# A change to a kernel

A Trainium2 kernel in raw Bass. Each change is traced through the code before it is run; then its result is given, and at the end why.

## The inputs

From the reference program:

~~~python
D_MODEL = 1024
BATCH = 1
SEQ = 1024
DEPTH = 1
CHUNK = 64
RET_HEADS = 8
RET_DQK = 64
RET_DV = 128
SB_HEADS = 8
SB_DH = 64
SB_BLOCK = 128
D_FF = 4 * D_MODEL
ROPE_BASE = 10000.0
EPS = 1e-6
RET_QK = RET_HEADS * RET_DQK
RET_V = RET_HEADS * RET_DV
SB_W = SB_HEADS * SB_DH
IN_SPLITS = (RET_QK, RET_QK, RET_V, RET_V, SB_W, SB_W, SB_W, D_MODEL, D_MODEL)
D_IN = 2 * RET_QK + 2 * RET_V + 3 * SB_W + 2 * D_MODEL
kernel_name = "hybrid_retention_stickbreaking_block"
_drawn_inputs = setup_inputs
def setup_inputs(seed: int = 0) -> dict:
    key = jax.random.key(seed)
    ks = jax.random.split(key, 18)
    nrm = jax.random.normal
    f32 = jnp.float32
    x = nrm(ks[0], (BATCH, SEQ, D_MODEL), f32)
    c = nrm(ks[1], (BATCH, D_MODEL), f32)
    offset = jax.random.randint(ks[2], (BATCH, 1), 0, 256, dtype=jnp.int32) * CHUNK
    positions = (offset + jnp.arange(SEQ, dtype=jnp.int32)[None, :]).astype(jnp.int32)
    ada_w = nrm(ks[3], (DEPTH, D_MODEL, 6 * D_MODEL), f32) * D_MODEL ** -0.5
    ada_b = 0.01 * nrm(ks[4], (DEPTH, 6 * D_MODEL), f32)
    pre_mix_g = 1.0 + 0.02 * nrm(ks[5], (DEPTH, D_MODEL), f32)
    post_mix_g = 1.0 + 0.02 * nrm(ks[6], (DEPTH, D_MODEL), f32)
    pre_ffn_g = 1.0 + 0.02 * nrm(ks[7], (DEPTH, D_MODEL), f32)
    post_ffn_g = 1.0 + 0.02 * nrm(ks[8], (DEPTH, D_MODEL), f32)
    w_in = nrm(ks[9], (DEPTH, D_MODEL, D_IN), f32) * D_MODEL ** -0.5
    ret_gn_g = 1.0 + 0.02 * nrm(ks[10], (DEPTH, RET_V), f32)
    w_ret_branch = nrm(ks[11], (DEPTH, RET_V, D_MODEL), f32) * RET_V ** -0.5
    w_sb_branch = nrm(ks[12], (DEPTH, SB_W, D_MODEL), f32) * SB_W ** -0.5
    w_out = nrm(ks[13], (DEPTH, D_MODEL, D_MODEL), f32) * D_MODEL ** -0.5
    w_ff1 = nrm(ks[14], (DEPTH, D_MODEL, D_FF), f32) * D_MODEL ** -0.5
    w_ff2 = nrm(ks[15], (DEPTH, D_FF, D_MODEL), f32) * D_FF ** -0.5
    return {"x": x, "c": c, "positions": positions, "ada_w": ada_w, "ada_b": ada_b,
            "pre_mix_g": pre_mix_g, "post_mix_g": post_mix_g, "pre_ffn_g": pre_ffn_g,
            "post_ffn_g": post_ffn_g, "w_in": w_in, "ret_gn_g": ret_gn_g,
            "w_ret_branch": w_ret_branch, "w_sb_branch": w_sb_branch, "w_out": w_out,
            "w_ff1": w_ff1, "w_ff2": w_ff2}
def setup_inputs(seed=0):
    import zlib
    import numpy as np
    out = dict(_drawn_inputs(seed))
    spreads = {}
    factors = {'ada_b': 3.199,
     'pre_mix_g': 3.441,
     'post_mix_g': 4.805,
     'pre_ffn_g': 53.121,
     'post_ffn_g': 81.11,
     'ret_gn_g': 60.729}
    for name, (base, spread) in spreads.items():
        noise = np.random.default_rng([zlib.crc32(name.encode()), seed]).standard_normal(out[name].shape)
        drawn = base * np.exp(spread * noise) if base else spread * noise
        out[name] = __import__('jax').numpy.asarray(drawn.astype(out[name].dtype))
    for name, factor in factors.items():
        out[name] = (out[name] * factor).astype(out[name].dtype)
    return out
~~~

## The kernel

This version passes the check below. Parts that the changes do not touch are left out, as marked.

~~~python
import math
from contextlib import ExitStack
import numpy as np
import concourse.bass as bass
from concourse import mybir
P = 128
D = 1024
S = 1024
T = S // P
KC = D // P
HALF = 512
CHUNK = 64
RET_HEADS, RET_DK, RET_DV = 8, 64, 128
SB_DH = 64
EPS = 1e-6
IN_SPLITS = (512, 512, 1024, 1024, 512, 512, 512, D, D)
PIECE = 2048
RAW = PIECE // 2
# ... lines 19 to 42 stand in the diff
EA_RET = EA_GATE + 8 * GATE_G
EA_MERGE = EA_RET + 8 * RET_G
EA_OUT = EA_MERGE
EA_FF = EA_OUT + OUT_TILES * OUT_G
EV_GATE = 0
EV_RET = EV_GATE + 8 * GATE_G
EV_MERGE = EV_RET + 12 * RET_G
ADA_V = 8
RAW_STICK = 0
RAW_STICK_IT = 6
# ... lines 53 to 63 stand in the diff
FIRST_UNIT = tuple(k for k, u in enumerate(UNITS) if u[3])
LAST_UNIT = tuple(k for k, u in enumerate(UNITS) if u[1] == 0)
STICK_TILE = ([("q", 0, 0), ("k", 0, 0)] +
              [("v", 0, t) for t in range(4)] + [("q", 0, 1), ("k", 0, 1), ("v", 0, 4), ("v", 0, 5), ("q", 1, 0), ("v", 0, 6), ("k", 1, 0), ("v", 0, 7)] +
# ... lines 68 to 87 left out
TT = ((0, 0), (1, 0), (0, 1), (1, 1))
# ... lines 89 to 101 left out
Q_WSLOT = (0, 1, 2, 3, 0, 1, 2)
# ... lines 103 to 107 left out
LAST_T = (4, 5, 6, 7, 0, 1, 2, 3)
SUM_SLOT = tuple((p + 1) % 3 for p in range(8))
T_ORDER = {P5: 1, P6: 2, P4: 3, P7: 4}
T_ORDER_1 = {P6: 1, P4: 2, P5: 3, P7: 4}
def w_tiles(g):
    return TL_W - 8 + FF2_TILES * (g - FF_PLAIN)
def w_unit(g):
    return FF_UNITS * FF_PLAIN + W_UNITS * (g - FF_PLAIN)
RX, RY, RZ = 6, 0, 2
RET_PROD = (((0, 0), None, 0, RX, True), (None, 2, 1, RY, True), ((4, 0), None, 2, RZ, True), (None, 0, 0, RX, False),
            (None, 1, 3, RX, False), ((4, 1), None, 1, RZ, True), (None, 3, 2, RY, False))
RET_SLOT = ((0, 1, 2, 3), (1, 2, 0, 3), (2, 0, 3, 1), (0, 3, 2, 1))
SUM_USE = (2, 0, 1, 3)
RING_X, RING_A, RING_B = range(3)
SUM_SLOTS = ((RING_X, RING_A, RING_B, RING_X), (RING_A, RING_B, RING_X, RING_A), (RING_B, RING_X, RING_A, RING_B), (RING_X, RING_A, RING_X, RING_A))
RING_AT = (((2, 6), (0, 4)), ((6, 6), (4, 4)), ((6, 6), (4, 4)), ((6, 6), None))
def sum_turn(g, j):
    return sum(row.count(SUM_SLOTS[g][j]) for row in SUM_SLOTS[:g]) + SUM_SLOTS[g][:j + 1].count(SUM_SLOTS[g][j])
B11, B21, B12, B22, BGA, BGB = range(6)
A_P1, A_P2, A_P6, A_P7, A_P5, A_P4, A_P3 = range(7)
V11, V12, V22, V21 = range(4)
A_STREAM = (0, 1, 3, 2)
A_PLACE = {V11: (4, 6), V12: (5, 9), V22: (8, 0), V21: (1, 2)}
A_U2 = (3, 7)
A_SOURCE = {A_P6: A_U2, A_P7: A_PLACE[V12], A_P5: A_PLACE[V11], A_P4: A_PLACE[V21], A_P3: A_PLACE[V22]}
A_SUMMED = {A_P6: (2, 4), A_P7: (5, 6), A_P5: (1, 3), A_P4: (7, 8), A_P3: (5, 6)}
A_RAW, A_SUM, A_PHI, A_WHI, A_WLO = (2 * RET_G, 5 * RET_G), 4 * RET_G, 2 * RET_G, 7 * RET_G, 9 * RET_G
# ... lines 135 to 140 stand in the diff
SUM_STORE = {f + n: (k, pair) for k, f in enumerate(SUM_FIRST) for n, pair in ((5, 0), (8, 1))}
class Steps:
    def __init__(self, eng, sem):
        self.eng, self.sem, self.n, self.add = eng, sem, 0, None
# ... lines 145 to 149 left out
        self.add, self.first, self.per = it * per, self.n, per
    def leave(self, turns):
        assert self.n - self.first == self.per, (self.n - self.first, self.per)
        self.n, self.add = self.first + turns * self.per, None
def build_block(nc, x, wstream, ada, ada_rows, smalls, pos, ident, maskd, dprime, adab, postg, out, m1_dram, mods, x2_dram, ops, aops):
# ... lines 155 to 158 left out
    with ctx:
        def sem(name):
            return ctx.enter_context(nc.semaphore(name))
        def sb(name, shape, dt, c=ctx):
            return c.enter_context(nc.sbuf_tensor(name, shape, dt))
# ... lines 164 to 178 left out
        with ExitStack() as c:
            a_hi = sb("a_hi", [P, KC, S], f32r, c)
            a_lo = sb("a_lo", [P, KC, S], f32r, c)
        with ExitStack() as c:
            ah_f = sb("ah_f", [P, KC, S], f32, c)
            al_f = sb("al_f", [P, KC, S], f32, c)
        with ExitStack() as c:
            ada_s = sb("ada_s", [P, 2 * ADA_V + 4, D], f32, c)
        with ExitStack() as c:
            hid = sb("hid", [P, 4, S], f32, c)
            w2 = sb("w2", [P, 4, RAW], f32, c)
            gtg2 = sb("gtg2", [P, D], f32, c)
            hs = sb("hs", [P, 2, HALF], f32, c)
            with ExitStack() as c2:
                f_hi = sb("f_hi", [P, 3, 2, HALF], f32r, c2)
                f_lo = sb("f_lo", [P, 3, 2, HALF], f32r, c2)
# ... lines 195 to 200 stand in the diff
            sb("start_gap", [P, 4 * D], f32, c)
            sq = sb("sq", [P, D], f32, c)
            ang = sb("ang", [P, T, 32], f32, c)
            angk = sb("angk", [P, T, 32], f32, c)
# ... lines 205 to 235 left out
        with ExitStack() as c:
            r_hi = sb("r_hi", [P, KC, S], f32r, c)
            r_lo = sb("r_lo", [P, KC, S], f32r, c)
            with ExitStack() as c2:
# ... lines 240 to 245 left out
                wide = sb("wide", [P, 2, HALF], f32, c2)
                dp = sb("dp", [P, 2, 2, P], f32, c2)
            with ExitStack() as c2:
                m1 = sb("m1", [P, KC, S], f32, c2)
# ... lines 250 to 253 left out
        with ExitStack() as c:
            rh_f = sb("rh_f", [P, KC, S], f32, c)
            rl_f = sb("rl_f", [P, KC, S], f32, c)
# ... lines 257 to 261 left out
        w_hi4, w_lo4 = (w[:, :, :].rearrange("p a (b n) -> p (a b) n", b=2) for w in (w_hi, w_lo))
# ... lines 263 to 266 left out
        def sum_parts(k, n):
            slot, cols = SUM_SLOT[2 * k + n // 2], slice(n % 2 * HALF, (n % 2 + 1) * HALF)
# ... lines 269 to 272 left out
        gtg1 = rh_f[:, 0:2, HALF:S]
        x_hi, x_lo = rh_f[:, 2:8, HALF:S], rl_f[:, :, HALF:S]
# ... lines 275 to 280 left out
        def halves(ap):
            return ap.rearrange("p (a n) -> p a n", a=2)
        gT = qkT[:, :, :].rearrange("p (h a) n -> p h (a n)", h=2)
        ps = ctx.enter_context(nc.psum_tensor("ps", [P, 8, HALF], f32))
# ... lines 285 to 288 left out
        kv_bank = ps[:, 7, 0:2 * RET_DV]
        def chunk_bank(u):
            return ps[:, 2 + u % 4 if u < 8 else 4 + (u - 8) % 3, :]
        def ada_at(n):
            return n if n < ADA_V else n + 4
        def x_slot(i):
            return xs[:, (i + 4) % T, :]
        def a_slot(n, h):
# ... lines 297 to 302 stand in the diff
            return px[0:1, (0, 2, 0, 0)[v] + hv, :]
        def tile_bank(n):
            return ps[:, n, :] if n < 2 else ps[:, 3, :] if n % 2 == 0 else ps[:, 7, :]
        def z_bank(x, w):
            return ps[:, x % 3, 0:w]
# ... lines 308 to 310 left out
        w_split, stick_whi, out_whi = sem("w_split"), sem("stick_whi"), sem("out_whi")
        gemm_done = sem("gemm_done")
        ev_act, ev_dve = sem("ev_act"), sem("ev_dve")
# ... lines 314 to 324 left out
        m1_out, m1_in, cols_in, cols_ready = sem("m1_out"), sem("m1_in"), sem("cols_in"), sem("cols_ready")
        dp_in, rot_done, qk_tr, qkT_ready = [sem("dp_in0"), sem("dp_in1")], sem("rot_done"), sem("qk_tr"), sem("qkT_ready")
        as_val, as_hi, as_out = sem("as_val"), sem("as_hi"), sem("as_out")
        ret_raw, rr_in = [sem("ret_raw0"), sem("ret_raw1")], [sem("rr_in_x"), sem("rr_in_a"), sem("rr_in_b")]
        ret_val, r_wsum, r_wph, r_whi, r_wlo, rot_part = sem("ret_val"), sem("r_wsum"), sem("r_wph"), sem("r_whi"), sem("r_wlo"), sem("rot_part")
# ... lines 330 to 332 left out
        sig_done, r_tr, r_gated, r_hi_done, r_lo_done = (
            sem("sig_done"), sem("r_tr"), sem("r_gated"), sem("r_hi_done"), sem("r_lo_done"))
        ar_val = [sem("ar_val0"), sem("ar_val1")]
        ar_mm, ar_copy, ar_add, ar_sig = sem("ar_mm"), sem("ar_copy"), sem("ar_add"), sem("ar_sig")
        gl_mm, mix_hi, mix_lo = sem("gl_mm"), sem("mix_hi"), sem("mix_lo")
        rows_in, gtg_ready, x_in = sem("rows_in"), sem("gtg_ready"), [sem("x_in_lo"), sem("x_in_hi"), sem("x_in_last")]
# ... lines 339 to 350 left out
        def _(sp):
# ... lines 352 to 355 left out
            xv = x.rearrange("(t p) d -> p t d", p=P)
# ... lines 357 to 439 left out
            def a_sums(o, slot, *after):
                sp.wait_ge(*after)
                for part, a in enumerate((a_hi, a_lo)):
                    dst = extra[:, part, :, :] if slot == 0 else a[:, 4:8, 0:HALF]
                    sp.dma_start(dst.bitcast(f32), aops[o, :, part, :, :]).then_inc(rr_in[slot], 16)
            sp.wait_ge(r_wlo, 9 * RET_G)
            a_value(A_P1, V11, gemm_done, TL_MERGE - 4)
            sp.wait_ge(o_done, 8 * RET_G)
# ... lines 448 to 456 left out
            sp.wait_ge(r_tr, 4 * RET_G)
            a_load(V22, 1, ar_val[1])
            sp.wait_ge(r_gated, 4 * RET_G)
            sp.wait_ge(r_wsum, A_SUM + 1)
            a_load(V21, 0, ret_raw[0])
            a_load(V21, 1, ret_raw[0])
# ... lines 463 to 469 stand in the diff
                         (w_split, 4 * n + 2 * slot - 2))
            def unit(g, j):
                return wstream[ds(2 * PC_FF + 8 * g + j, 1), :, :].rearrange("a p n -> (a p) n")
            def ff_second(g, b, after):
                sp.wait_ge(*after)
# ... lines 475 to 480 left out
            sp.dma_start(xb[:, 3, :], x.rearrange("(t p) d -> p t d", p=P)[:, 7, :]).then_inc(x_in[2], 16)
# ... lines 482 to 550 left out
        def _(pool):
            def piece(n, use, slot, free):
                if free is not None:
                    pool.wait_ge(gemm_done, free)
                for h in range(2):
                    part = slice(h * RAW, (h + 1) * RAW)
                    pool.wait_ge(raw_full[h], 16 * use)
                    nc.gpsimd.tensor_tensor(w_hi[:, slot, part], raw[:, h, :], zero[:, 0:1].broadcast_to([P, RAW]), ALU.add).then_inc(w_split, 1)
                    pool.wait_ge(w_split, 4 * n + 2 * h + 1)
                    nc.gpsimd.tensor_tensor(w_lo[:, slot, part], raw[:, h, :], w_hi[:, slot, part].bitcast(f32),
                                            ALU.subtract).then_inc(w_split, 1)
# ... lines 562 to 582 left out
            for g in range(RET_G):
# ... lines 584 to 607 left out
                pool.wait_ge(r_wsum, 4 * g + 3)
# ... lines 609 to 611 left out
                pool.wait_ge(r_wsum, 4 * g + 4)
                ret_low(s3, raw[:, 0, :])
                ret_low(s1, w_val[:, s1, :], r_whi, 7 * g + 4)
                pool.wait_ge(ret_raw[1], 16 * (5 * g + 4))
                ret_low(s2, raw[:, 1, :], r_whi, 7 * g + 5)
                pool.wait_ge(ret_raw[0], 16 * (2 * g + 2))
                ret_low(s0, raw[:, 0, :], r_whi, 7 * g + 6)
                pool.wait_ge(ret_raw[1], 16 * (5 * g + 5))
                ret_low(s3, raw[:, 1, :], r_whi, 7 * g + 7)
            def a_low(n, h, value):
                slot = a_slot(n, h)
                nc.gpsimd.tensor_tensor(w_lo4[:, slot, :], value, w_hi4[:, slot, :].bitcast(f32), ALU.subtract).then_inc(r_wlo, 1)
            for n in (A_P1, A_P2):
                for h in range(2):
                    pool.wait_ge(ar_val[h], 16 * (n + 1))
                    nc.gpsimd.tensor_tensor(w_hi4[:, a_slot(n, h), :], w_val[:, a_slot(n, h), :], zero[:, 0:1].broadcast_to([P, RAW]), ALU.add).then_inc(r_wph, 1)
                    pool.wait_ge(r_wph, A_PHI + 2 * n + h + 1)
                    a_low(n, h, w_val[:, a_slot(n, h), :])
            for n in (A_P6, A_P7, A_P5, A_P4, A_P3):
# ... lines 631 to 642 stand in the diff
                    pool.wait_ge(out_whi, 2 * (j - 5) + h + 1)
                    nc.gpsimd.tensor_tensor(w_lo[:, j % 2, part], raw[:, h, :], w_hi[:, j % 2, part].bitcast(f32),
                                            ALU.subtract).then_inc(w_split, 2)
            def add(out_, in0, in1, op):
                return nc.gpsimd.tensor_tensor(out_, in0, in1, op)
            def low(g, u, slot, src):
                pool.wait_ge(ff_whi, FF_UNITS * g + u + 1)
                add(w_lo4[:, slot, :], src, w_hi4[:, slot, :].bitcast(f32), ALU.subtract).then_inc(ff_wlo, 1)
# ... lines 651 to 767 left out
        def _(pe):
# ... lines 769 to 777 left out
            def piece_T(n, slot, xh, xl, free, bank=lambda j: pg[:, j % 4, :], chunks=KC, cols=256, order=TT, after=None):
                pe.wait_ge(w_split, 4 * n + 4)
                for j, (m, th) in enumerate(order):
                    if free(j) is not None:
                        pe.wait_ge(*free(j))
                    tile(bank(j),
                         lambda k: tuple(w[:, slot, k * cols + m * P:k * cols + (m + 1) * P] for w in (w_hi, w_lo)),
                         lambda k: (xh[:, k, th * HALF:(th + 1) * HALF], xl[:, k, th * HALF:(th + 1) * HALF]),
                         chunks)
                    if after:
                        after(j)
# ... lines 789 to 841 left out
            def passes(outp, hi, lo, r_hi_, r_lo_, start, stop, skip=False):
                nc.tensor.matmul(outp, hi, r_hi_, start=start, stop=False, skip_group_check=skip)
                nc.tensor.matmul(outp, hi, r_lo_, start=False, stop=False, skip_group_check=skip)
                return nc.tensor.matmul(outp, lo, r_hi_, start=False, stop=stop, skip_group_check=skip)
# ... lines 846 to 1083 left out
            for n in range(7):
                start = n in (A_P1, A_P2, A_P5, A_P4)
                if n in (A_P6, A_P7):
                    pe.wait_ge(rr_in[n - A_P6], 32 * 7)
                if n in (A_P5, A_P3):
                    pe.wait_ge(rr_in[0 if n == A_P5 else 1], 32 * 8)
                for m in range(4):
                    h, out_ = m // 2, ps[:, A_BANKS[n][m], :]
                    if m % 2 == 0:
                        pe.wait_ge(r_wlo, A_WLO + 2 * n + h + 1)
                    if a_free(n, m) is not None:
                        pe.wait_ge(*a_free(n, m))
                    for k in range(4):
                        wh, wl = (w[:, a_slot(n, h), k * 256 + m % 2 * P:k * 256 + (m % 2 + 1) * P] for w in (w_hi4, w_lo4))
                        last = passes(out_, wh, wl, *a_operand(n, k), start and k == 0, k == 3, not start)
                    last.then_inc(ar_mm, 1)
# ... lines 1100 to 1109 stand in the diff
                if u >= 4:
                    pe.wait_ge(n2_split, 2 * (u - 3))
                for q in range(4):
                    src = xb[:, q, c * P:(c + 1) * P] if th else x_lo[:, 2 * q + c // 4, (c % 4) * P:(c % 4 + 1) * P]
                    last = nc.tensor.transpose(px[:, u % 4, q * P:(q + 1) * P], src, id_f[:, :])
# ... lines 1115 to 1128 stand in the diff
                return tuple(w[:, slot, c * HALF:(c + 1) * HALF] for w in (w_hi4, w_lo4))
            def hidden_half(slot, c, t):
                return tuple(f[:, slot, c, t * P:(t + 1) * P] for f in (f_hi, f_lo))
            def ff_hidden(g, order):
                for j, (c, th) in enumerate(order):
                    pe.wait_ge(ff_wlo, FF_UNITS * g + c + 1)
                    if j >= 4 or isinstance(g, int) and g == 0:
                        pe.wait_ge(ev_act, EA_FF + 8 * g + j - 3)
# ... lines 1137 to 1174 left out
            def hidden_product(g, q, banks, start, free):
# ... lines 1176 to 1178 left out
                for m in range(2):
                    pe.wait_ge(*free(m))
                    for k in range(4):
                        wh, wl = (w[:, Q_WSLOT[q], k * 256 + m * P:k * 256 + (m + 1) * P] for w in (w_hi4, w_lo4))
# ... lines 1183 to 1238 left out
        def _(act):
# ... lines 1240 to 1438 left out
            def a_high(n, h):
                act.wait_ge(r_wsum, A_SUM + A_SUMMED[n][h])
                if h == 0:
                    act.wait_ge(ar_mm, 4 * (n - 1))
                nc.scalar.activation(w_hi4[:, a_slot(n, h), :], a_place(A_SOURCE[n][h]), ACT.Copy).then_inc(r_whi, 1)
            def a_copy(n, c, th):
                for m in range(4):
                    act.wait_ge(ar_mm, 4 if n == A_P1 else 4 * n + m + 1)
                    nc.scalar.activation(gated(c + m, th), ps[:, A_X[m], :], ACT.Copy).then_inc(ar_copy, 1)
            def a_sigmoid(q):
                fh, th = A_QUAD[q]
                for m in range(4):
                    act.wait_ge(ar_add, 4 * q + m + 1)
                    nc.scalar.activation(gated(4 * fh + m, th), gated(4 * fh + m, th), ACT.Sigmoid).then_inc(ar_sig, 1)
# ... lines 1453 to 1457 left out
            a_copy(A_P6, 4, 0)
            a_high(A_P5, 0)
            a_high(A_P5, 1)
            a_sigmoid(0)
            a_copy(A_P7, 0, 1)
# ... lines 1463 to 1484 stand in the diff
                nc.scalar.activation(root, mean, ACT.Sqrt, bias=tiny[:, 91:92]).then_inc(sem, 1)
            def square_y(t):
                act.wait_ge(ev_act, EA_OUT + (16 if t < 4 else 29 + t - 4))
                root_mean_square(y[:, t, :], tiny[:, t:t + 1], tiny[:, 16 + t:17 + t], y_root)
# ... lines 1489 to 1497 left out
            def out_high(j, h):
                act.wait_ge(raw_full[h], 16 * (RAW_OUT // 2 + j + 1))
                act.wait_ge(gemm_done, TL_OUT + OUT_TILES * (j - 1))
                nc.scalar.activation(w_hi[:, j % 2, h * RAW:(h + 1) * RAW], raw[:, h, :], ACT.Copy).then_inc(out_whi, 1)
            def ff_high(c):
                act.wait_ge(raw_full[c % 2], 16 * (RAW_FF // 2 + c // 2 + 1))
                act.wait_ge(gemm_done, TL_FF - 4 if c < 2 else TL_FF)
                nc.scalar.activation(w_hi4[:, c, :], raw[:, c % 2, :], ACT.Copy).then_inc(ff_whi, 1)
            act.wait_ge(cols_ready, 1)
            for e in range(OUT_TILES * OUT_G):
# ... lines 1508 to 1515 stand in the diff
                    for t in range(4, 7):
                        act.dma_start(x_hi[:, 2 * t - 8:2 * t - 6, :], halves(xv[:, t, :])).then_inc(x_in[1], 16)
                if 0 <= idx < 4:
# ... lines 1519 to 1554 left out
            def sums_high(k):
                for n, ready in enumerate((5, 6, 6, 8)):
                    hi, _, value = sum_parts(k, n)
# ... lines 1558 to 1725 left out
        def _(dve):
# ... lines 1727 to 1909 left out
            def ret_group(g, sub, it):
# ... lines 1911 to 1996 left out
                def low(u):
                    th, h = divmod(u, 2)
                    cols = slice(th * HALF, (th + 1) * HALF)
                    dve.wait_ge(r_hi_done, 4 * g + u + 1)
                    hi, lo = (t[:, ds(2 * g + h, 1), cols].rearrange("p a n -> p (a n)") for t in (r_hi, r_lo))
                    V.tensor_tensor(lo, wide[:, u % 2, :], hi.bitcast(f32), ALU.subtract).then_inc(r_lo_done, 1)
                dve.wait_ge(m1_out, 32)
                for u in range(4):
                    th, h = divmod(u, 2)
                    dve.wait_ge(r_tr, 4 * g + u + 1)
                    if u == 0:
                        dve.wait_ge(ev_dve, ev + 12)
                    if u >= 2:
                        dve.wait_ge(r_lo_done, 4 * g + u - 1)
                    V.tensor_tensor(wide[:, u % 2, :], px[:, u % 2, :], gT[:, h, th * HALF:(th + 1) * HALF], ALU.mult).then_inc(r_gated, 1)
# ... lines 2012 to 2014 left out
                dve.wait_ge(r_lo_done, 4 * g + 4)
# ... lines 2016 to 2020 left out
            def a_difference(out_, in0, in1):
                V.tensor_tensor(a_place(out_), a_place(in0), a_place(in1), ALU.subtract).then_inc(r_wsum, 1)
            def a_add(q, m):
                fh, th = A_QUAD[q]
                dst = gated(4 * fh + m, th)
                n = (A_P2, A_P5, A_P4, A_P3)[q]
# ... lines 2027 to 2049 stand in the diff
            V.tensor_tensor(shift2[:, :], shift2[:, :], sm[:, C_ADAB + 24:C_ADAB + 32], ALU.add).then_inc(cols_ready, 1)
            (v11a, v11b), (v12a, v12b), (v22a, v22b), (v21a, v21b) = (A_PLACE[v] for v in (V11, V12, V22, V21))
            dve.wait_ge(ret_raw[0], 16 * (A_RAW[0] + 3))
            a_difference(v11a, v12a, v11a)
            dve.wait_ge(r_wsum, A_SUM + 1)
            dve.wait_ge(r_gated, 4 * RET_G)
            a_difference(A_U2[0], v22a, v11a)
            dve.wait_ge(ret_raw[1], 16 * (A_RAW[1] + 2))
            a_difference(v11b, v12b, v11b)
            dve.wait_ge(ar_val[1], 48)
            dve.wait_ge(r_wsum, A_SUM + 3)
            dve.wait_ge(r_lo_done, 4 * RET_G)
# ... lines 2062 to 2064 left out
            a_add(0, 0)
            a_add(0, 1)
            dve.wait_ge(ret_raw[0], 16 * (A_RAW[0] + 5))
            dve.wait_ge(r_wsum, A_SUM + 4)
            a_difference(v21a, A_U2[0], v21a)
# ... lines 2070 to 2084 stand in the diff
            dve.wait_ge(gtg_ready, 1)
            def x_tile(t):
                return x_lo[:, 2 * t:2 * t + 2, :] if t < 4 else x_hi[:, 2 * t - 8:2 * t - 6, :] if t < 7 else halves(xb[:, 3, :])
            def add_y(t):
# ... lines 2089 to 2091 left out
                if t in (0, 4, 7):
                    dve.wait_ge(*{0: (x_in[0], 64), 4: (x_in[1], 48), 7: (x_in[2], 16)}[t])
                V.tensor_tensor(halves(y[:, t, :]), halves(y[:, t, :]), x_tile(t), ALU.add).then_inc(x2_ready, 1)
            def norm_x2(t):
# ... lines 2096 to 2100 left out
                V.tensor_scalar(halves(xb[:, t - 4, :]) if t >= 4 else x_tile(t), halves(y[:, t, :]),
                                tiny[:, 40 + t:41 + t], None, ALU.mult).then_inc(n2_x, 1)
            def split_h2(u):
                th, c = divmod(u, KC)
                cols = slice(th * HALF, (th + 1) * HALF)
                dve.wait_ge(n2_sc, u + 1)
                V.tensor_copy(r_hi[:, c, cols], px[:, u % 4, :]).then_inc(n2_split, 1)
# ... lines 2108 to 2132 left out
            def times_gain(d):
                cols, t = slice(d * HALF, (d + 1) * HALF), LAST_T[-1]
# ... lines 2135 to 2307 left out
            def ff_last(g):
# ... lines 2309 to 2315 left out
                for n in range(16):
                    t, d = LAST_T[n // 2], n % 2
                    dst = y[:, t, d * HALF:(d + 1) * HALF]
# ... lines 2319 to 2333 left out
def weight_pieces(w_in, w_ret, w_sb, w_out, w_ff1, w_ff2):
    at = dict(zip(("qr", "kr", "vr", "gr", "qs", "ks", "vs", "ar", "as"), np.cumsum((0,) + IN_SPLITS[:-1])))
    def tall(w, *cols):
        block = np.concatenate([w[:, a:a + n] for a, n in cols], axis=1)
        return block.reshape(KC, P, 256).transpose(1, 0, 2).reshape(P, PIECE)
    def flat(w, row, col):
        return w[row:row + HALF, col:col + HALF].reshape(4, P, HALF).transpose(1, 0, 2).reshape(P, PIECE)
    ps = []
    for g in range(STICK_G):
        a, b = 256 * g, 256 * g + 128
        ps += [tall(w_in, (at["qs"] + a, 128), (at["ks"] + a, 128)), tall(w_in, (at["vs"] + a, 256)),
# ... lines 2345 to 2352 stand in the diff
            units = [w_ff1[:, a:a + P].reshape(KC, P, P).transpose(1, 0, 2).reshape(P, RAW) for a in range(512 * g, 512 * g + 512, P)]
        else:
            units = [w_ff1[k:k + HALF, a:a + 256].reshape(4, P, 256).transpose(1, 0, 2).reshape(P, RAW)
                     for k in (0, HALF) for a in (512 * g, 512 * g + 256)]
        units += [w_ff2[a:a + 256, d:d + HALF].reshape(2, P, HALF).transpose(1, 0, 2).reshape(P, RAW)
                  for a in (512 * g, 512 * g + 256) for d in (0, HALF)]
        ps += [np.concatenate(units[j:j + 2], axis=1) for j in range(0, 8, 2)]
# ... lines 2360 to 2369 stand in the diff
def decay_tables():
    lg = np.log1p(-(2.0 ** (-5.0 - np.arange(RET_HEADS))))
    n = np.arange(P)
    row = np.exp((n[:, None] + 1) * lg[None, :])
# ... lines 2374 to 2382 left out
def kernel(x, c, positions, ada_w, ada_b, pre_mix_g, post_mix_g, pre_ffn_g, post_ffn_g,
# ... lines 2384 to 2387 left out
    cols = lambda v: np.asarray(v).reshape(-1, P).T
# ... lines 2389 to 2411 left out
    args = [nc.dram_tensor(k, v.shape, mybir.dt.from_np(v.dtype), kind="ExternalInput").ap() for k, v in ins.items()]
    args.append(nc.dram_tensor("out", (S, D), mybir.dt.float32, kind="ExternalOutput").ap())
    for name, shape in (("m1_dram", (P, KC, S)), ("mods", (4, D)), ("x2_dram", (P, T, D)), ("ops", (7, P, 2, 4, HALF)),
                        ("aops", (4, P, 2, 4, HALF))):
        args.append(nc.dram_tensor(name, shape, mybir.dt.float32).ap())
# ... lines 2417 to 2419 left out
~~~

## The check

Each version is built for the chip and then run in the instruction-level simulator with its race detector on. The run must end, and the outputs must be finite and agree with the reference within bounds. A version can fail by a data race, a semaphore race, a deadlock, NaN or inf, wrong values, a read of memory that it has not written, or a refusal by the build. The simulator fills memory that was never written with NaN and refuses most reads of bytes that still belong to an earlier tile.

## Change 1, to the kernel above

~~~diff
--- before.py
+++ after.py
@@ -19,24 +19,23 @@
 STICK_G, STICK_TILES = 2, 16
 GATE_G, GATE_TILES = 2, 16
 RET_G, RET_TILES = 4, 18
-MERGE_G, MERGE_TILES = 4, 4
-MERGE_ORDER = (2, 3, 0, 1)
 OUT_G, OUT_TILES = 8, 4
 FF_G, FF_TILES = 8, 36
 FF_UNITS, FF_PRODS, FF_EVS = 11, 7, 32
 PC_STICK = 0
 PC_GATE = PC_STICK + 3 * STICK_G
 PC_MERGE = PC_GATE + 3 * GATE_G
-PC_OUT = PC_MERGE + MERGE_G
+PC_OUT = PC_MERGE
 PC_FF = PC_OUT + OUT_G
 PC_RET = PC_FF + 4 * FF_G
 PC_AR = PC_RET + 3 * RET_G
-PIECES = PC_AR + 4
+PC_BR = PC_AR + 4
+PIECES = PC_BR + 4
 TL_STICK = 1
 TL_GATE = TL_STICK + STICK_G * STICK_TILES
 TL_RET = TL_GATE + GATE_G * GATE_TILES
 TL_MERGE = TL_RET + RET_G * RET_TILES
-TL_OUT = TL_MERGE + MERGE_G * MERGE_TILES
+TL_OUT = TL_MERGE
 TL_FF = TL_OUT + OUT_G * OUT_TILES
 EA_STICK = 0
 EA_GATE = EA_STICK + 16 * STICK_G
@@ -53,11 +52,11 @@
 RAW_GATE = RAW_STICK + STICK_G * RAW_STICK_IT
 RAW_RET = RAW_GATE + 6 * GATE_G
 RAW_MERGE = RAW_RET
-RAW_OUT = RAW_MERGE + 2 * MERGE_G
+RAW_OUT = RAW_MERGE
 RAW_FF = RAW_OUT + 2 * OUT_G
 C_C, C_PREMIX, C_PREFFN, C_ADAB, C_GN = 0, 8, 16, 24, 72
 C_KDEC, C_ROW2, C_ROW, C_CHUNK, C_FREQ, C_END = 80, 88, 96, 104, 108, 140
-MIX = [(c, slice(0, S)) for c in (4, 5, 6, 7, 0, 1)] + [(c, slice(th * HALF, (th + 1) * HALF)) for th in range(2) for c in (2, 3)]
+MIX = [(c, 0) for c in (4, 5, 6, 7, 0, 1, 2, 3)] + [(c, 1) for c in (0, 4, 1, 5, 2, 6, 3, 7)]
 UNITS = tuple(u for i in range(T) for u in ([(i, 0, i + 1, True)] if i < 4 else [(i, i - 3, i + 1, True), (i, 0, i - 3, False)]))
 N_UNITS = len(UNITS)
 ALL_UNITS = 4 * N_UNITS
@@ -135,6 +134,12 @@
 A_X, A_Z = (6, 7, 0, 1), (2, 3, 4, 5)
 A_BANKS = (A_X, A_Z, A_X, A_X, A_Z, A_X, A_Z)
 A_QUAD = ((0, 0), (1, 1), (0, 1), (1, 0))
+B_PLACE = {V11: (4, 6), V12: (5, 0), V22: (8, 9), V21: (1, 2)}
+B_SOURCE = {A_P1: B_PLACE[V11], A_P2: B_PLACE[V21], A_P6: A_U2, A_P7: B_PLACE[V12], A_P5: B_PLACE[V11], A_P4: B_PLACE[V21], A_P3: B_PLACE[V22]}
+B_BANKS = ((6, 7, 4, 5), (0, 1, 2, 3))
+B_QUAD = ((0, 1), (1, 0), (0, 0), (1, 1))
+B_VAL, B_HI = 48, 20
+B_MM, B_COPY, B_ADD, B_SUM, B_WHI, B_WLO = 28, 12, 16, A_SUM + 8, A_WHI + 10, A_WLO + 14
 SUM_FIRST = (3, 12, 24, 37)
 SUM_PASSES = {f + n: (k, lo, lo + 2) for k, f in enumerate(SUM_FIRST) for n, lo in ((0, 0), (1, 2), (2, 4), (3, 6), (4, 8), (6, 10))}
 SUM_HIGH = {f + n: (k, pair) for k, f in enumerate(SUM_FIRST) for n, pair in ((4, 0), (6, 1))}
@@ -195,6 +200,8 @@
             with ExitStack() as c2:
                 fs_f = sb("fs_f", [P, 6, D], f32, c2)
         sb("region_a", [P, 2 * KC * S], f32)
+        with ExitStack() as c:
+            extra_f = sb("extra_f", [P, 2, 4, HALF], f32, c)
         extra = sb("extra", [P, 2, 4, HALF], f32r)
         with ExitStack() as c:
             xs = sb("xs", [P, T, D], f32, c)
@@ -297,6 +304,13 @@
             return 2 * ((n + 1) % 2) + h
         def a_place(at):
             return m1[:, at, :] if at < 8 else raw[:, at - 8, :]
+        def b_acc(q, m):
+            return (ah_f[:, 4 + m, 0:HALF], rl_f[:, m, HALF:S], al_f[:, 4 + m, HALF:S], rh_f[:, m, HALF:S])[q]
+        def b_first(m):
+            return ah_f[:, 4 + m, HALF:S]
+        def mixed(u):
+            c, th = MIX[u]
+            return m1[:, c, 0:HALF] if th == 0 else b_first(c) if c < 4 else b_acc(3, c - 4)
         def gated(c, th):
             return (al_f if c < 4 else ah_f)[:, c % 4, th * HALF:(th + 1) * HALF]
         def ada_bank(v, hv):
@@ -463,7 +477,20 @@
             a_sums(1, 1, ar_mm, 8)
             a_sums(2, 0, ar_mm, 12)
             a_sums(3, 1, ar_mm, 16)
+            def b_load(v, h, sem):
+                sp.dma_start(a_place(B_PLACE[v][h]), wstream[2 * (PC_BR + A_STREAM[v]) + h, :, :]).then_inc(sem, 16)
+            sp.wait_ge(r_wsum, A_SUM + 8)
+            sp.wait_ge(r_wlo, A_WLO + 10)
+            for h in range(2):
+                b_load(V11, h, ret_raw[0])
+            sp.wait_ge(r_wlo, A_WLO + 12)
+            for h in range(2):
+                b_load(V21, h, ar_val[0])
             sp.wait_ge(r_wlo, A_WLO + 14)
+            for h in range(2):
+                b_load(V12, h, ret_raw[1])
+                b_load(V22, h, ret_raw[1])
+            sp.wait_ge(r_wlo, B_WLO + 14)
             with sp.Fori(PC_MERGE, PC_FF) as n:
                 for slot in range(2):
                     load(wstream[ds(2 * n + slot, 1), :, :].rearrange("a p n -> (a p) n"), slot,
@@ -631,12 +658,14 @@
                 for h in range(2):
                     pool.wait_ge(r_whi, A_WHI + 2 * (n - A_P6) + h + 1)
                     a_low(n, h, a_place(A_SOURCE[n][h]))
-            for i in range(MERGE_G):
-                if i < 2:
-                    pool.wait_ge(ar_mm, 24 + 4 * i)
-                piece(PC_MERGE + i, RAW_MERGE // 2 + i + 1, i % 2, None if i < 2 else TL_MERGE + MERGE_TILES * (i - 1))
+            for n in range(7):
+                for h in range(2):
+                    pool.wait_ge(r_whi, B_WHI + 2 * n + h + 1)
+                    a_low(n + 7, h, a_place(B_SOURCE[n][h]))
             for j in range(5):
-                piece(PC_OUT + j, RAW_OUT // 2 + j + 1, j % 2, TL_OUT + OUT_TILES * (j - 1))
+                if j < 2:
+                    pool.wait_ge(ar_mm, B_MM + 24 + 4 * j)
+                piece(PC_OUT + j, RAW_OUT // 2 + j + 1, j % 2, None if j < 2 else TL_OUT + OUT_TILES * (j - 1))
             for j in range(5, OUT_G):
                 for h in range(2):
                     part = slice(h * RAW, (h + 1) * RAW)
@@ -1100,10 +1129,33 @@
                     for u in {(A_P1, 0): (0, 1), (A_P1, 2): (2,), (A_P1, 3): (3,)}.get((n, m), ()):
                         r_transposed(RET_G - 1, u)
             pe.wait_ge(r_lo_done, 4 * RET_G)
-            for i in range(MERGE_G):
-                piece_T(PC_MERGE + i, i % 2, r_hi, r_lo,
-                        lambda j: (ar_add, 8 + 4 * i + j + 1) if i < 2 else (ev_dve, EV_MERGE + 4 * (i - 2) + j + 1),
-                        bank=lambda j: ps[:, (A_X, A_Z)[i % 2][j], :])
+            def b_operand(n, k):
+                if n == A_P5:
+                    return tuple(extra[:, part, k, :] for part in range(2))
+                if n == A_P6:
+                    return tuple(a[:, 4 + k, HALF:S] for a in (a_hi, a_lo))
+                c, th = {A_P1: (0, 1), A_P2: (4, 1), A_P7: (0, 0), A_P4: (4, 0), A_P3: (4, 1)}[n]
+                return tuple(r[:, c + k, th * HALF:(th + 1) * HALF] for r in (r_hi, r_lo))
+            def b_free(n, m):
+                if n == A_P1:
+                    return ar_add, (8 if m < 2 else 12) + m + 1
+                if n == A_P2:
+                    return ar_add, (8 + 2 if m < 2 else 12 - 2) + m + 1
+                return {A_P6: (ar_copy, B_COPY + m + 1), A_P7: (ar_copy, B_COPY + 4 + m + 1), A_P5: (ar_add, B_ADD + m + 1),
+                        A_P4: (ar_copy, B_COPY + 8 + m + 1), A_P3: (ar_add, B_ADD + 4 + m + 1)}[n]
+            for n in range(7):
+                start = n in (A_P1, A_P2, A_P5, A_P4)
+                if n in (A_P6, A_P5, A_P3):
+                    pe.wait_ge(as_val, B_VAL + {A_P6: 8, A_P5: 9, A_P3: 13}[n])
+                for m in range(4):
+                    h, out_ = m // 2, ps[:, B_BANKS[n in (A_P2, A_P5, A_P3)][m], :]
+                    if m % 2 == 0:
+                        pe.wait_ge(r_wlo, B_WLO + 2 * n + h + 1)
+                    pe.wait_ge(*b_free(n, m))
+                    for k in range(4):
+                        wh, wl = (w[:, a_slot(n + 7, h), k * 256 + m % 2 * P:k * 256 + (m % 2 + 1) * P] for w in (w_hi4, w_lo4))
+                        last = passes(out_, wh, wl, *b_operand(n, k), start and k == 0, k == 3, not start)
+                    last.then_inc(ar_mm, 1)
             def h2_transposed(u):
                 th, c = divmod(u, KC)
                 pe.wait_ge(n2_x, 4 * (th + 1))
@@ -1115,14 +1167,14 @@
                 last.then_inc(n2_tr, 1)
             for p in range(OUT_G):
                 if p == 4:
-                    pe.wait_ge(mix_lo, 10)
+                    pe.wait_ge(mix_lo, 16)
                 def after(t):
                     idx = 4 * p + t % 4 - 24
                     if 0 <= idx < 4:
                         h2_transposed(2 * idx)
                         h2_transposed(2 * idx + 1)
                 piece_N(PC_OUT + p, p % 2, a_hi, a_lo,
-                        lambda t: (ev_act, EA_OUT + 4 * p + t % 4 - 3) if p else (ev_dve, EV_MERGE + 11 + t),
+                        lambda t: (ev_act, EA_OUT + 4 * p + t % 4 - 3) if p else (ar_add, B_ADD + 8 + (t + 2) % 4 + 1),
                         after=after, tiles=range(4 * (p // 4), 4 * (p // 4) + 4),
                         ready=(lambda k: (mix_lo, k + 1)) if p == 0 else None)
             def weight_half(slot, c):
@@ -1463,22 +1515,72 @@
             for n in (A_P4, A_P3):
                 for h in range(2):
                     a_high(n, h)
+            def b_high(n, h):
+                if n in (A_P1, A_P2):
+                    act.wait_ge(*((ret_raw[0], 16 * (A_RAW[0] + 7)) if n == A_P1 else (ar_val[0], 64)))
+                else:
+                    act.wait_ge(r_wsum, B_SUM + A_SUMMED[n][h])
+                if h == 0:
+                    act.wait_ge(ar_mm, 4 * (n + 6))
+                nc.scalar.activation(w_hi4[:, a_slot(n + 7, h), :], a_place(B_SOURCE[n][h]), ACT.Copy).then_inc(r_whi, 1)
+            def b_copy(n, q, m):
+                act.wait_ge(ar_mm, B_MM + (4 if n == A_P1 else 4 * n + m + 1))
+                nc.scalar.activation(b_acc(q, m), ps[:, B_BANKS[0][m], :], ACT.Copy).then_inc(ar_copy, 1)
+            def b_sum_high(done, dst, src):
+                act.wait_ge(as_val, B_VAL + done)
+                nc.scalar.activation(dst, src, ACT.Copy).then_inc(as_hi, 1)
+            def mix_high(u):
+                c, th = MIX[u]
+                act.wait_ge(gl_mm, 2 + (u + 1 if u < 8 else 12 + (u - 8) // 2 + 1))
+                if u > 8:
+                    act.wait_ge(mix_lo, u)
+                nc.scalar.activation(a_hi[:, c, th * HALF:(th + 1) * HALF], mixed(u), ACT.Copy).then_inc(mix_hi, 1)
             a_sigmoid(1)
+            b_sum_high(3, r_hi[:, 0:4, 0:HALF], rl_f[:, 0:4, 0:HALF])
+            for h in range(2):
+                b_high(A_P1, h)
             a_sigmoid(2)
-            act.wait_ge(r_lo_done, 4 * RET_G)
-            act.wait_ge(w_split, 4 * PC_MERGE + 1)
-            act.dma_start(m1[:, :, :], m1_dram[:, :, :]).then_inc(m1_in, 16)
+            b_sum_high(5, a_hi[:, 4:8, HALF:S], al_f[:, 4:8, HALF:S])
+            b_sum_high(6, extra[:, 0, :, :], extra_f[:, 1, :, :])
+            for h in range(2):
+                b_high(A_P2, h)
             a_sigmoid(3)
-            for u, (c, cols) in enumerate(MIX):
-                act.wait_ge(gl_mm, 2 + (4 * (u // 2 + 1) if u < 6 else 14 if u < 8 else 16))
-                nc.scalar.activation(a_hi[:, c, cols], m1[:, c, cols], ACT.Copy).then_inc(mix_hi, 1)
-            act.wait_ge(gemm_done, TL_OUT)
+            for m in range(4):
+                b_copy(A_P1, 0, m)
+            for n in (A_P6, A_P7):
+                for h in range(2):
+                    b_high(n, h)
+            b_sum_high(12, r_hi[:, 4:8, HALF:S], rl_f[:, 4:8, HALF:S])
+            for m in range(4):
+                b_copy(A_P6, 3, m)
+            for h in range(2):
+                b_high(A_P5, h)
+            act.wait_ge(as_val, B_VAL + 11)
+            for m in range(4):
+                b_copy(A_P7, 2, m)
+                if m == 2:
+                    act.wait_ge(r_lo_done, 4 * RET_G)
+                    act.wait_ge(r_wlo, B_WLO + 10)
+                    act.dma_start(m1[:, 3:8, :], m1_dram[:, 3:8, :]).then_inc(m1_in, 16)
+                    act.dma_start(m1[:, 0:1, :], m1_dram[:, 0:1, :]).then_inc(m1_in, 16)
+            for h in range(2):
+                b_high(A_P4, h)
+            mix_high(0)
+            mix_high(1)
+            act.wait_ge(r_wlo, B_WLO + 12)
+            act.dma_start(m1[:, 1:3, :], m1_dram[:, 1:3, :]).then_inc(m1_in, 16)
+            for h in range(2):
+                b_high(A_P3, h)
+            for u in range(2, 12):
+                mix_high(u)
             xv = x.rearrange("(t p) d -> p t d", p=P)
-            act.dma_start(gtg1, halves(mods[0:1, :].broadcast_to([P, D]))).then_inc(rows_in, 16)
-            act.dma_start(x_hi[:, 0:2, :], halves(adab[2:3, :].broadcast_to([P, D]))).then_inc(rows_in, 16)
-            act.dma_start(x_hi[:, 2:4, :], halves(postg[0:1, :].broadcast_to([P, D]))).then_inc(rows_in, 16)
-            for q in range(4):
-                act.dma_start(x_lo[:, 2 * q:2 * q + 2, :], halves(xv[:, q, :])).then_inc(x_in[0], 16)
+            def rows_loads():
+                act.wait_ge(mix_lo, 16)
+                act.dma_start(gtg1, halves(mods[0:1, :].broadcast_to([P, D]))).then_inc(rows_in, 16)
+                act.dma_start(x_hi[:, 0:2, :], halves(adab[2:3, :].broadcast_to([P, D]))).then_inc(rows_in, 16)
+                act.dma_start(x_hi[:, 2:4, :], halves(postg[0:1, :].broadcast_to([P, D]))).then_inc(rows_in, 16)
+                for q in range(4):
+                    act.dma_start(x_lo[:, 2 * q:2 * q + 2, :], halves(xv[:, q, :])).then_inc(x_in[0], 16)
             scratch = gate[:, :, :].rearrange("p a n -> p (a n)")
             def root_mean_square(src, mean, root, sem, squares=scratch):
                 own(nc.scalar.activation(squares, src, ACT.Square, scale=D ** -0.5, accum_out=mean))
@@ -1508,8 +1610,14 @@
                 p, q = divmod(e % 16, 4)
                 idx = e - 16
                 act.wait_ge(gemm_done, TL_OUT + e + 1)
-                if e in (0, 2):
-                    act.wait_ge(mix_lo, 6 if e == 0 else 10)
+                if e == 0:
+                    act.wait_ge(mix_lo, 8)
+                    act.wait_ge(gl_mm, 2 + 12)
+                elif e < 3:
+                    mix_high(10 + 2 * e)
+                    mix_high(11 + 2 * e)
+                elif e == 3:
+                    rows_loads()
                 nc.scalar.activation(y[:, 4 * (e // 16) + q, p * 256:(p + 1) * 256], pg[:, e % 4, 0:256], ACT.Copy).then_inc(ev_act, 1)
                 if idx == -1:
                     act.wait_ge(gtg_ready, 1)
@@ -2027,23 +2135,31 @@
                 dve.wait_ge(ar_mm, 4 * n + m + 1)
                 dve.wait_ge(ar_copy, (m + 1, 8 + m + 1, 8 + m + 1, 4 + m + 1)[q])
                 V.tensor_tensor(dst, gated(m, 1) if q == 1 else dst, ps[:, A_BANKS[n][m], :], ALU.subtract if q == 2 else ALU.add).then_inc(ar_add, 1)
-            def merge(i, after=None):
-                g = MERGE_ORDER[i]
-                for j in range(4):
-                    m, th = TT[j]
-                    c, cols = 2 * g + m, slice(th * HALF, (th + 1) * HALF)
-                    dve.wait_ge(gemm_done, TL_MERGE + MERGE_TILES * i + j + 1)
-                    dve.wait_ge(ar_sig, 4 * A_QUAD.index((c // 4, th)) + c % 4 + 1)
-                    V.tensor_tensor(gated(c, th), ps[:, (A_X, A_Z)[i % 2][j], :], gated(c, th), ALU.mult).then_inc(ev_dve, 1)
-                    dve.wait_ge(ev_dve, EV_MERGE + 4 * i + j + 1)
-                    V.tensor_tensor(m1[:, c, cols], m1[:, c, cols], gated(c, th), ALU.add).then_inc(gl_mm, 1)
-                    if after:
-                        after(j)
-            def split_mixed(lo, hi):
-                for u in range(lo, hi):
-                    c, cols = MIX[u]
-                    dve.wait_ge(mix_hi, u + 1)
-                    V.tensor_tensor(a_lo[:, c, cols], m1[:, c, cols], a_hi[:, c, cols].bitcast(f32), ALU.subtract).then_inc(mix_lo, 1)
+            def b_step(out_, in0, in1, op, after=0):
+                if after:
+                    dve.wait_ge(as_val, B_VAL + after)
+                V.tensor_tensor(out_, in0, in1, op).then_inc(as_val, 1)
+            def b_add(q, m):
+                n = (A_P2, A_P5, A_P4, A_P3)[q]
+                dve.wait_ge(ar_mm, B_MM + 4 * n + m + 1)
+                dve.wait_ge(ar_copy, B_COPY + (m + 1, 8 + m + 1, 8 + m + 1, 4 + m + 1)[q])
+                V.tensor_tensor(b_acc(q, m), b_acc(2 if q == 1 else q, m), ps[:, B_BANKS[q != 2][m], :], ALU.subtract if q == 2 else ALU.add).then_inc(ar_add, 1)
+            def b_gated(q, m):
+                fh, th = B_QUAD[q]
+                dve.wait_ge(ar_add, B_ADD + 4 * q + m + 1)
+                dve.wait_ge(ar_sig, 4 * A_QUAD.index((fh, th)) + m + 1)
+                V.tensor_tensor(b_acc(q, m) if q else b_first(m), b_acc(q, m), gated(4 * fh + m, th), ALU.mult).then_inc(ev_dve, 1)
+            def b_merge(q, m):
+                fh, th = B_QUAD[q]
+                sb = m1[:, 4 * fh + m, th * HALF:(th + 1) * HALF]
+                value = b_acc(q, m) if q else b_first(m)
+                dve.wait_ge(ev_dve, EV_MERGE + 4 * q + m + 1)
+                V.tensor_tensor(sb if th == 0 else value, sb, value, ALU.add).then_inc(gl_mm, 1)
+            def mix_low(u):
+                c, th = MIX[u]
+                cols = slice(th * HALF, (th + 1) * HALF)
+                dve.wait_ge(mix_hi, u + 1)
+                V.tensor_tensor(a_lo[:, c, cols], mixed(u), a_hi[:, c, cols].bitcast(f32), ALU.subtract).then_inc(mix_lo, 1)
             dve.wait_ge(cols_in, 32)
             own(V.tensor_tensor(scale2[:, :], scale2[:, :], sm[:, C_ADAB + 32:C_ADAB + 40], ALU.add))
             own(V.scalar_tensor_tensor(scale2[:, :], scale2[:, :], 1.0, sm[:, C_PREFFN:C_PREFFN + KC], ALU.add, ALU.mult))
@@ -2070,15 +2186,81 @@
             a_difference(v21b, A_U2[1], v21b)
             a_add(0, 2)
             a_add(0, 3)
-            for q in range(1, 4):
-                for m in range(4):
-                    a_add(q, m)
-            dve.wait_ge(m1_in, 16)
-            for i in range(MERGE_G - 1):
-                merge(i)
-                if i:
-                    split_mixed(2 * i - 2, 2 * i)
-            merge(MERGE_G - 1, lambda j: split_mixed(*((4, 4), (4, 6), (6, 8), (8, 10))[j]))
+            for m in range(4):
+                a_add(1, m)
+            h11, l11, h21, l21, h12, l12, h22, l22 = (r[:, c:c + 4, th * HALF:(th + 1) * HALF] for c, th in ((0, 1), (0, 0), (4, 1), (4, 0)) for r in (rh_f, rl_f))
+            x1, x2_ = extra_f[:, 1, :, :], al_f[:, 4:8, HALF:S]
+            dve.wait_ge(ar_mm, 20)
+            b_step(x1, h11, l11, ALU.add)
+            b_step(h21, x1, h21, ALU.subtract, 1)
+            b_step(l21, h21, l21, ALU.subtract, 2)
+            for m in range(4):
+                a_add(2, m)
+            dve.wait_ge(ar_mm, 24)
+            b_step(x2_, h22, l21, ALU.subtract, 3)
+            b_step(x2_, x2_, l22, ALU.add, 4)
+            b_step(x1, x2_, x1, ALU.add, 5)
+            for m in range(4):
+                a_add(3, m)
+            (v11a, v11b), (v12a, v12b), (v22a, v22b), (v21a, v21b) = (B_PLACE[v] for v in (V11, V12, V22, V21))
+            dve.wait_ge(ret_raw[1], 16 * (A_RAW[1] + 6))
+            dve.wait_ge(r_wlo, B_WLO + 1)
+            a_difference(v11a, v12a, v11a)
+            dve.wait_ge(r_wsum, B_SUM + 1)
+            a_difference(A_U2[0], v22a, v11a)
+            dve.wait_ge(r_wlo, B_WLO + 2)
+            a_difference(v11b, v12b, v11b)
+            dve.wait_ge(r_wsum, B_SUM + 3)
+            a_difference(A_U2[1], v22b, v11b)
+            a_difference(v12a, v22a, v12a)
+            a_difference(v12b, v22b, v12b)
+            dve.wait_ge(as_hi, B_HI + 1)
+            b_step(r_lo[:, 0:4, 0:HALF], l21, h21, ALU.subtract, 6)
+            dve.wait_ge(as_hi, B_HI + 2)
+            b_step(a_lo[:, 4:8, HALF:S], x2_, ah_f[:, 4:8, HALF:S], ALU.subtract)
+            dve.wait_ge(as_hi, B_HI + 3)
+            b_step(extra[:, 1, :, :], x1, extra_f[:, 0, :, :], ALU.subtract)
+            for m in range(4):
+                b_add(0, m)
+            dve.wait_ge(r_wlo, B_WLO + 4)
+            dve.wait_ge(r_wsum, B_SUM + 4)
+            a_difference(v21a, A_U2[0], v21a)
+            a_difference(v21b, A_U2[1], v21b)
+            dve.wait_ge(ar_mm, B_MM + 8)
+            b_step(h12, h12, ah_f[:, 4:8, HALF:S], ALU.subtract, 8)
+            b_step(h12, h12, x2_, ALU.subtract, 10)
+            b_step(l12, h12, l12, ALU.add, 11)
+            dve.wait_ge(as_hi, B_HI + 4)
+            b_step(r_lo[:, 4:8, HALF:S], l12, h12, ALU.subtract)
+            dve.wait_ge(ar_mm, B_MM + 12)
+            for m in range(4):
+                b_gated(0, m)
+            for m in range(4):
+                b_add(1, m)
+                b_gated(1, m)
+                if m == 0:
+                    dve.wait_ge(m1_in, 32)
+                b_merge(1, m)
+                if m:
+                    mix_low(m - 1)
+            dve.wait_ge(m1_in, 48)
+            for m in range(4):
+                b_add(2, m)
+                b_gated(2, m)
+                b_merge(2, m)
+                mix_low(3 + m)
+            mix_low(7)
+            for m in range(4):
+                b_merge(0, m)
+            for m in range(4):
+                b_add(3, m)
+                b_gated(3, m)
+                b_merge(3, m)
+                if m:
+                    mix_low(8 + 2 * m - 2)
+                    mix_low(8 + 2 * m - 1)
+            mix_low(14)
+            mix_low(15)
             dve.wait_ge(rows_in, 48)
             own(V.tensor_tensor(gtg1, gtg1, x_hi[:, 0:2, :], ALU.add))
             V.tensor_tensor(gtg1, gtg1, x_hi[:, 2:4, :], ALU.mult).then_inc(gtg_ready, 1)
@@ -2345,8 +2527,6 @@
                tall(w_in, (at["qs"] + b, 128), (at["ks"] + b, 128))]
     for g in range(GATE_G):
         ps += [tall(w_in, (at["as"] + 512 * g + 256 * j, 256)) for j in range(2)] + [flat(w_sb, 0, 512 * g)]
-    for g in range(MERGE_G):
-        ps.append(tall(w_ret, (256 * MERGE_ORDER[g], 256)))
     ps += [tall(w_out, (256 * g, 256)) for g in range(4)] * 2
     for g in range(FF_G):
         if g < FF_PLAIN:
@@ -2360,10 +2540,10 @@
     for g in range(RET_G):
         ps += [tall(w_in, (at["qr"] + 128 * g, 128), (at["kr"] + 128 * g, 128)),
                tall(w_in, (at["vr"] + 256 * g, 256)), tall(w_in, (at["gr"] + 256 * g, 256))]
-    for k in (0, HALF):
-        for f in (0, HALF):
-            units = [w_in[k:k + HALF, at["ar"] + f + 256 * h:at["ar"] + f + 256 * h + 256].reshape(4, P, 256).transpose(1, 0, 2).reshape(P, RAW) for h in range(2)]
-            ps.append(np.concatenate(units, axis=1))
+    for wide, col in ((w_in, at["ar"]), (w_ret, 0)):
+        for k in (0, HALF):
+            for f in (col, col + HALF):
+                ps.append(np.concatenate([wide[k:k + HALF, a:a + 256].reshape(4, P, 256).transpose(1, 0, 2).reshape(P, RAW) for a in (f, f + 256)], axis=1))
     assert len(ps) == PIECES
     w = np.stack(ps).reshape(PIECES, P, 2, RAW).transpose(0, 2, 1, 3)
     return np.ascontiguousarray(w.reshape(2 * PIECES, P, RAW))
~~~

### Trace

1. The diff, in order.
- Constants: MERGE goes, `PC_OUT = PC_MERGE`, `TL_OUT = TL_MERGE`, `RAW_OUT = RAW_MERGE`, four `PC_BR` pieces added; `MIX` becomes 16 (chunk, half) units.
- `B_*` tables: weight places in `m1`/`raw`, banks, quadrants, offsets.
- `extra_f` aliases `extra`; helpers `b_acc`, `b_first`, `mixed`.
- SP: loads of the four B weights on `ret_raw`, `ar_val`.
- Pool: 14 more `a_low`, then the OUT pieces with a new guard.
- PE: seven products replace the merge; OUT's free lambda and its `mix_lo` wait at `p == 4` change.
- ACT: `b_high`, `b_copy`, `b_sum_high`, `mix_high`, split `m1` load, `rows_loads`.
- DVE: `b_step`, `b_add`, `b_gated`, `b_merge`, `mix_low`.
- Host: `w_ret` packed as `w_in`'s block is.

2. Is the algebra right? `x1 = h11 + l11` is A11. Then `l21` becomes A11 - A21 = S3, and `x2_ = h22 - l21 + l22` is S2. `x1 = x2_ + x1` is S1, and `h12`, `l12` give A12 - S2 = S4. Weights: V12-V11, V22-T1, V22-V12, U2-V21. The operands in `b_operand` and `B_SOURCE` pair P1=A11·V11, P2=A12·V21, P6=S2·T2, P7=S3·T3, P5=S1·T1, P4=A22·T4, P3=S4·V22. The copies store P1, P1+P6, P1+P6+P7. `b_add` makes C11, C22, C21, C12, and `B_QUAD` gives (0,1), (1,0), (0,0), (1,1) with token half 1 as row 1. The values agree.

3. Do the `as_val` counts meet? DVE steps are 1-3, 4-6, then the lows 7, 8, 9, then 10, 11, 12, and low 13. P6 waits for 8, P5 for 9, P3 for 13, and `b_sum_high(12, ...)` for 12. All are reachable and exact.

4. Is `extra` free when `x1` is written? P5 of the first set reads it and ends at `ar_mm` 20; `dve.wait_ge(ar_mm, 20)` precedes. `x2_` lies in `al_f[:, 4:8, HALF:S]`, which is a sum slot by no printed `a_sums`; its older readers precede 24 products on PE. Nothing suspicious is printed here.

5. First PSUM users. `A_X = (6,7,0,1)`, `A_Z = (2,3,4,5)`. New P1 uses 6, 7, 4, 5 with `ar_add` 9, 10, 15, 16: bank 6 was read by `a_add(2,0)` (9), bank 4 by `a_add(3,2)` (15). New P2 uses 0, 1, 2, 3 with 11, 12, 13, 14: also exact. P6 waits for P1's copy, P7 for P6's, P4 for P7's; P5 waits for `b_add(0,m)` and P3 for `b_add(1,m)`. These close.

6. Which weight slots do the new products use? `a_slot(n, h)` returns `2 * ((n + 1) % 2) + h`. For n+7: P1 gives (8%2)=0, slots 0, 1; P2 slots 2, 3; P4 (12) gives 13%2=1, slots 2, 3; P3 (13) gives 14%2=0, slots 0, 1. `b_high` waits for `4 * (n + 6)`: product n+7 reuses the slots of product n+5, which ends at 4(n+6). That is exact.

7. Does the first OUT piece respect that parity? Pool runs `pool.wait_ge(ar_mm, B_MM + 24 + 4 * j)` and `piece(PC_OUT + j, ..., j % 2, None ...)`. For j=0 it waits for 28+24 = 52 and writes `w_hi[:, 0, :]` and `w_lo[:, 0, :]`, which are w_hi4/w_lo4 slots 0 and 1. 52 is the end of P4, whose slots were 2 and 3. P3 is the reader of slots 0 and 1, and its increments are 53 to 56. In the earlier set n=6 gave slots 2, 3 and n=5 gave 0, 1, so 24 was right there; adding 7 flipped the parity, while this guard did not flip.

8. Does something else hold Pool back? The raw load starts after `sp.wait_ge(r_wlo, B_WLO + 14)`, when Pool has written P3's last low half. PE's P3 starts its second half only after the same count, and its four tiles carry 12 matmuls each. `raw_full` depends on the DMA alone, and `w_split` on Pool. No wait on `ar_mm` 56 or on `gemm_done` stands before the write, since `free` is None. So Pool may overwrite slot 0 while P3's matmuls read it. Nothing orders the pair.

9. Are the OUT banks free? The free lambda for p=0 is `(ar_add, B_ADD + 8 + (t + 2) % 4 + 1)`, thus +11, +12, +9, +10: `b_add(2, ...)`, banks 4, 5, 6, 7. OUT evacuates `pg[:, e % 4, ...]`. The definition of `pg` is left out. The printed lines constrain it: the removed lambda `EV_MERGE + 11 + t` released banks 0, 1 (old i=2, j=2, 3) and 2, 3 (i=3, j=0, 1), and `px[:, u % 2]` is interleaved with A_P1 in banks 6, 7, 0, 1, so px cannot begin at 0. That fits `pg` as banks 0-3. The new P3 sits in banks 0-3, and its reader is `b_add(3, m)` at B_ADD+13 to +16.

10. Does `ready` cover it? `(mix_lo, k + 1)` lets tile 0 begin at `mix_lo` 1, which DVE issues inside the q=1 loop; even `mix_lo` 8 comes from `mix_low(7)`, before `b_add(3, 0)`. So with +11 PE may start writing bank 0 while DVE has still to read P3 out of it. The Trainium skill's PSUM page says that the chip does not arbitrate between engines on a bank, so only a semaphore could order these. None is printed.

11. Deadlock check. `mix_high(0)` and `(1)` wait for `gl_mm` 3 and 4, which need `m1_in` 32 only, issued earlier on ACT. DVE's wait for 48 needs the third load, behind `r_wlo` +12, whose producers precede. `mix_high(9)` waits for `mix_lo` 9, given by `mix_low(8)`, which follows `b_merge(3, 1)`. e=1, 2 supply units 12-15 and e=3 waits for 16. No cycle appears.

12. Is the split `m1` load safe? Chunks 3-7 and 0 go after `B_WLO + 10`, when P6, P7 and P5 places (3, 7, 5, 0, 4, 6) are used; chunks 1-2 go after +12. It closes.

13. Forecast: the algebra, counts and liveness hold. Two accesses do not: Pool's write of weight slot 0 against P3's reads, certain to be unordered from printed lines alone, and OUT's first tiles against `b_add(3, m)` in banks 0-3. The slot race is met first. Both are data races, and the detector is expected to stop there before any wrong value is compared.

Verdict before the run: it fails with a data race (chance of passing: 5 in 100).

### Result

The version read memory that it had not written, or went out of bounds.

~~~text
RuntimeError: Attempt to read data for sbuf tensor rh_f (id: 80) accessed memory that's potentially conflicting with
  - r_hi (line 168, 
~~~

## Trying a fix

The message, cut after "line 168", refuses a read through `rh_f` of bytes `r_hi` still owns. `b_step(x1, h11, l11, ALU.add)` is the first such read: retention wrote those bytes as `r_hi`, while the added `h11` line names them through `rh_f`. The same slip recurs in `h21`, `h22`, `h12`, their low views, `ah_f` after ACT wrote `a_hi`, `x2_` after DVE wrote `a_lo`, and `extra_f[:, 0]` after ACT wrote `extra`. Each read needs its last writer's tensor, viewed by `bitcast(f32)`; scratch writes stay on the fp32 tensors. Steps 7 and 8 hold: P3 reads slots 0 and 1 until `ar_mm` 56. Steps 9 and 10 likely hold, since `pg` is left out; waiting for `b_add(3, m)` also covers the old count.

~~~diff
--- before.py
+++ after.py
@@ -665,5 +665,5 @@
             for j in range(5):
                 if j < 2:
-                    pool.wait_ge(ar_mm, B_MM + 24 + 4 * j)
+                    pool.wait_ge(ar_mm, B_MM + 28 - 4 * j)
                 piece(PC_OUT + j, RAW_OUT // 2 + j + 1, j % 2, None if j < 2 else TL_OUT + OUT_TILES * (j - 1))
             for j in range(5, OUT_G):
@@ -1175,5 +1175,5 @@
                         h2_transposed(2 * idx + 1)
                 piece_N(PC_OUT + p, p % 2, a_hi, a_lo,
-                        lambda t: (ev_act, EA_OUT + 4 * p + t % 4 - 3) if p else (ar_add, B_ADD + 8 + (t + 2) % 4 + 1),
+                        lambda t: (ev_act, EA_OUT + 4 * p + t % 4 - 3) if p else (ar_add, B_ADD + 12 + t + 1),
                         after=after, tiles=range(4 * (p // 4), 4 * (p // 4) + 4),
                         ready=(lambda k: (mix_lo, k + 1)) if p == 0 else None)
@@ -2189,15 +2189,16 @@
             for m in range(4):
                 a_add(1, m)
-            h11, l11, h21, l21, h12, l12, h22, l22 = (r[:, c:c + 4, th * HALF:(th + 1) * HALF] for c, th in ((0, 1), (0, 0), (4, 1), (4, 0)) for r in (rh_f, rl_f))
+            h21, l21, h12, l12 = (r[:, c:c + 4, th * HALF:(th + 1) * HALF] for c, th in ((0, 0), (4, 1)) for r in (rh_f, rl_f))
+            e11, f11, e21, f21, e12, f12, e22, f22 = (r[:, c:c + 4, th * HALF:(th + 1) * HALF].bitcast(f32) for c, th in ((0, 1), (0, 0), (4, 1), (4, 0)) for r in (r_hi, r_lo))
             x1, x2_ = extra_f[:, 1, :, :], al_f[:, 4:8, HALF:S]
             dve.wait_ge(ar_mm, 20)
-            b_step(x1, h11, l11, ALU.add)
-            b_step(h21, x1, h21, ALU.subtract, 1)
-            b_step(l21, h21, l21, ALU.subtract, 2)
+            b_step(x1, e11, f11, ALU.add)
+            b_step(h21, x1, e21, ALU.subtract, 1)
+            b_step(l21, h21, f21, ALU.subtract, 2)
             for m in range(4):
                 a_add(2, m)
             dve.wait_ge(ar_mm, 24)
-            b_step(x2_, h22, l21, ALU.subtract, 3)
-            b_step(x2_, x2_, l22, ALU.add, 4)
+            b_step(x2_, e22, l21, ALU.subtract, 3)
+            b_step(x2_, x2_, f22, ALU.add, 4)
             b_step(x1, x2_, x1, ALU.add, 5)
             for m in range(4):
@@ -2216,9 +2217,9 @@
             a_difference(v12b, v22b, v12b)
             dve.wait_ge(as_hi, B_HI + 1)
-            b_step(r_lo[:, 0:4, 0:HALF], l21, h21, ALU.subtract, 6)
+            b_step(r_lo[:, 0:4, 0:HALF], l21, e21, ALU.subtract, 6)
             dve.wait_ge(as_hi, B_HI + 2)
-            b_step(a_lo[:, 4:8, HALF:S], x2_, ah_f[:, 4:8, HALF:S], ALU.subtract)
+            b_step(a_lo[:, 4:8, HALF:S], x2_, a_hi[:, 4:8, HALF:S].bitcast(f32), ALU.subtract)
             dve.wait_ge(as_hi, B_HI + 3)
-            b_step(extra[:, 1, :, :], x1, extra_f[:, 0, :, :], ALU.subtract)
+            b_step(extra[:, 1, :, :], x1, extra[:, 0, :, :].bitcast(f32), ALU.subtract)
             for m in range(4):
                 b_add(0, m)
@@ -2228,9 +2229,9 @@
             a_difference(v21b, A_U2[1], v21b)
             dve.wait_ge(ar_mm, B_MM + 8)
-            b_step(h12, h12, ah_f[:, 4:8, HALF:S], ALU.subtract, 8)
-            b_step(h12, h12, x2_, ALU.subtract, 10)
-            b_step(l12, h12, l12, ALU.add, 11)
+            b_step(h12, e12, a_hi[:, 4:8, HALF:S].bitcast(f32), ALU.subtract, 8)
+            b_step(h12, h12, a_lo[:, 4:8, HALF:S].bitcast(f32), ALU.subtract, 10)
+            b_step(l12, h12, f12, ALU.add, 11)
             dve.wait_ge(as_hi, B_HI + 4)
-            b_step(r_lo[:, 4:8, HALF:S], l12, h12, ALU.subtract)
+            b_step(r_lo[:, 4:8, HALF:S], l12, e12, ALU.subtract)
             dve.wait_ge(ar_mm, B_MM + 12)
             for m in range(4):
~~~

Every sum now reads through its last writer's tensor; scratch results are read through the fp32 tensors that wrote them. No semaphore count changes. OUT's first weight write now follows P3, and its first tiles follow `b_add(3, m)`. Neither wait closes a cycle: `b_add(3, 3)` precedes `mix_low(12)`, which needs ACT's `e == 1`. The remaining risk is another fault in left-out lines that the early stop hid, chiefly a race over `raw` or `m1`. Chance of passing: 62 in 100.

The patched version passed the check.

The pass confirms that no refused read remains. The patched version was not run on a chip. For the refused reads, the patch only quiets the check: addresses and values stay the same. No run tested the two wait edits alone. The first makes Pool wait until P3 has read weight slots 0 and 1; the second rests on step 9's inference about `pg`, whose definition is left out, and may order more than needed. "No semaphore count changes" holds for increments; thresholds changed.

## Why change 1 failed

The check refuses most reads of bytes that still belong to an earlier tile. For these overlaid tensors that means that bytes are read through the tensor that last wrote them, or a bitcast of it. Before the change, `low(u)` obeyed it with `hi.bitcast(f32)`.

DVE already waited on `r_lo_done` and on `ar_mm` 20 before its first sum. By the code, a chip would have read the same values there before the patch (not run).

The trace in hindsight. Step 2 checked the algebra of the sums and step 4 checked only when `extra` and `al_f` were free. No step asked under which name the operand bytes had been written. The tuple `for r in (rh_f, rl_f)`, beside `low(u)` reading `r_hi` and writing `r_lo`, showed the mismatch.

Step 4 was also false in its count and its conclusion: `ar_mm` rises once per tile, four times per product, so 24 marks six products, not 24, and the suspicious read of `h11` and `l11` was printed there. Step 13 was false in finding only two accesses at fault: the `x1` step, which runs before any B product, makes a read that the check refuses, so the slot race came first only of the two that it named. Its forecast that a data race would end the run, repeated in the verdict, was false too: the run stopped on a refused read.

The two races that the trace named recount correctly from the printed lines, the second only if `pg` is banks 0 to 3, though no run reported either. `a_slot(13, h)` gives slots 0 and 1, while `B_MM + 24` = 52 is P4's end. The patched version waits for 56 there, and for `b_add(3, m)` before OUT's first tiles; its pass does not show that either race would have been reported.

To carry over. When a change makes an engine read a region that more than one tensor overlays, list for each operand the name under which its bytes were last written, and check that the read uses that name or its bitcast.
